# A change to a kernel

A Trainium2 kernel in Tile. Each change is traced through the code before it is run; then its result is given, and at the end why.

## The inputs

From the reference program:

~~~python
D_MODEL = 1024
BATCH = 1
SEQ = 512
DEPTH = 2
MEM_TOKENS = 256
GRID_W = 64
A_HEADS = 4
A_HEAD_DIM = D_MODEL // 8
A_WIDTH = A_HEADS * A_HEAD_DIM
A_CONV = 5
A_CHUNK = 128
B_HEADS = 8
B_HEAD_DIM = D_MODEL // 16
B_WIDTH = B_HEADS * B_HEAD_DIM
NA_ROWS = 8
NA_COLS = 16
C_HEADS = 8
C_HEAD_DIM = D_MODEL // 16
C_WIDTH = C_HEADS * 2 * C_HEAD_DIM
Q_BLOCK = 128
X_HEADS = 4
X_HEAD_DIM = D_MODEL // X_HEADS
FFN_HIDDEN = -(-8 * D_MODEL // (3 * 256)) * 256
ROPE_THETA = 10000.0
LN_EPS = 1e-5
DEEPNORM_ALPHA = (2 * DEPTH) ** 0.25
DEEPNORM_BETA = (8 * DEPTH) ** -0.25
N_EVEN = (DEPTH + 1) // 2
N_ODD = DEPTH // 2
EVEN_IN = 4 * A_WIDTH + 4 * A_HEADS + 3 * B_WIDTH
STATE_NEG = -1e30
kernel_name = 'hybrid_mlstm_natten_diffattn_encoder'
_drawn_inputs = setup_inputs
def setup_inputs(seed: int = 0) -> dict:
    key = jax.random.key(seed)
    ks = jax.random.split(key, 20)
    def nrm(kk, shape, scale):
        return jax.random.normal(kk, shape, jnp.float32) * scale
    x = nrm(ks[0], (BATCH, SEQ, D_MODEL), 1.0)
    mem = nrm(ks[1], (BATCH, MEM_TOKENS, D_MODEL), 1.0)
    even_w_in = nrm(ks[2], (N_EVEN, D_MODEL, EVEN_IN), D_MODEL ** -0.5)
    i_bias = nrm(ks[3], (N_EVEN, 2 * A_HEADS), 0.1)
    f_lin = jnp.linspace(3.0, 6.0, A_HEADS, dtype=jnp.float32)
    f_bias = jnp.concatenate([f_lin, f_lin])[None, :] + nrm(ks[4], (N_EVEN, 2 * A_HEADS), 0.1)
    even_gate_b = jnp.concatenate([i_bias, f_bias], axis=-1)
    even_conv_w = nrm(ks[5], (N_EVEN, A_CONV, 2 * A_WIDTH), A_CONV ** -0.5)
    even_rpb = nrm(ks[6], (N_EVEN, B_HEADS, 2 * NA_ROWS - 1, 2 * NA_COLS - 1), 0.02)
    even_w_out = nrm(ks[7], (N_EVEN, A_WIDTH + B_WIDTH, D_MODEL), (A_WIDTH + B_WIDTH) ** -0.5 * DEEPNORM_BETA)
    odd_w_in = nrm(ks[8], (N_ODD, D_MODEL, 3 * C_WIDTH), D_MODEL ** -0.5)
    odd_lambda = nrm(ks[9], (N_ODD, 4, C_HEAD_DIM), 0.1)
    odd_subln_g = 1.0 + nrm(ks[10], (N_ODD, 2 * C_HEAD_DIM), 0.02)
    odd_w_out = nrm(ks[11], (N_ODD, C_WIDTH, D_MODEL), C_WIDTH ** -0.5 * DEEPNORM_BETA)
    mem_wq = nrm(ks[12], (DEPTH, D_MODEL, D_MODEL), D_MODEL ** -0.5)
    mem_wkv = nrm(ks[13], (DEPTH, D_MODEL, 2 * D_MODEL), D_MODEL ** -0.5)
    mem_wo = nrm(ks[14], (DEPTH, D_MODEL, D_MODEL), D_MODEL ** -0.5 * DEEPNORM_BETA)
    ffn_w_gu = nrm(ks[15], (DEPTH, D_MODEL, 2 * FFN_HIDDEN), D_MODEL ** -0.5)
    ffn_w_down = nrm(ks[16], (DEPTH, FFN_HIDDEN, D_MODEL), FFN_HIDDEN ** -0.5 * DEEPNORM_BETA)
    ln_g = 1.0 + nrm(ks[17], (DEPTH, 3, D_MODEL), 0.02)
    ln_b = nrm(ks[18], (DEPTH, 3, D_MODEL), 0.02)
    return {'x': x, 'mem': mem, 'even_w_in': even_w_in, 'even_gate_b': even_gate_b,
            'even_conv_w': even_conv_w, 'even_rpb': even_rpb, 'even_w_out': even_w_out,
            'odd_w_in': odd_w_in, 'odd_lambda': odd_lambda, 'odd_subln_g': odd_subln_g,
            'odd_w_out': odd_w_out, 'mem_wq': mem_wq, 'mem_wkv': mem_wkv, 'mem_wo': mem_wo,
            'ffn_w_gu': ffn_w_gu, 'ffn_w_down': ffn_w_down, 'ln_g': ln_g, 'ln_b': ln_b}
def setup_inputs(seed=0):
    import zlib
    import numpy as np
    out = dict(_drawn_inputs(seed))
    spreads = {}
    factors = {'even_rpb': 55.82, 'odd_lambda': 8.0, 'odd_subln_g': 22.396}
    for name, (base, spread) in spreads.items():
        noise = np.random.default_rng([zlib.crc32(name.encode()), seed]).standard_normal(out[name].shape)
        drawn = base * np.exp(spread * noise) if base else spread * noise
        out[name] = __import__('jax').numpy.asarray(drawn.astype(out[name].dtype))
    for name, factor in factors.items():
        out[name] = (out[name] * factor).astype(out[name].dtype)
    return out
~~~

## The kernel

This version passes the check below. Parts that the changes do not touch are left out, as marked.

~~~python
import math
from contextlib import ExitStack
import numpy as np
import concourse.bass as bass
import concourse.tile as tile
from concourse import mybir
from concourse._compat import with_exitstack
F32 = mybir.dt.float32
F32R = mybir.dt.float32r
AF = mybir.ActivationFunctionType
ALU = mybir.AluOpType
AX = mybir.AxisListType
# ... lines 13 to 37 left out
class Trunk:
    def __init__(self, ctx, tc, a, stop=6):
# ... lines 40 to 43 left out
        self.pp = e(tc.tile_pool(name="pp", bufs=1, space=PSUM))
        self.cp = e(tc.tile_pool(name="cp", bufs=1))
        self.wp = e(tc.tile_pool(name="wp", bufs=1))
# ... lines 47 to 61 left out
        return self.pp.tile([P, 512], F32, tag=tag, bufs=4, name=self.nm(tag))
# ... lines 63 to 67 left out
        def new(tag, bufs=2, w=512, dt=F32):
            return pool.tile([P, w], dt, tag=tag, bufs=bufs, name=self.nm(tag))
        return new
    def small(self, w, bufs=4, tag="s"):
        return self.sp.tile([P, w], F32, tag=f"{tag}{w}", bufs=bufs, name=self.nm(f"{tag}{w}"))
    def job(self, gen):
        j = Job(gen)
        self.jobs.append(j)
        return j
# ... lines 77 to 87 left out
        at = max([self.clock + delay] + [s[0] + apart for s in self.soon])
# ... lines 89 to 102 left out
    def run(self, gen):
        return self.need(self.job(gen))
# ... lines 105 to 112 left out
        raw = self.wp.tile([P, 1024], F32, tag="raw", bufs=2, name=self.nm("raw"))
        hi = self.wp.tile([P, 1024], F32R, tag="whi", bufs=5, name=self.nm("whi"))
# ... lines 115 to 141 left out
    def tproj_halves(self, srcs):
        ws = [self.chunk(s) for s in srcs]
        banks = [self.bank("pj") for _ in srcs]
        for half in range(2):
            tk = slice(half * 256, (half + 1) * 256)
            for i, ((hi, lo), b) in enumerate(zip(ws, banks)):
                for k in range(KB):
                    c = slice(k * P, (k + 1) * P)
                    self.mm3(b[:, tk], hi[:, c], lo[:, c], self.xh[:, k, tk], self.xl[:, k, tk], k == 0, k == KB - 1)
# ... lines 151 to 153 left out
    def nproj(self, srcs, w, ntb, xh=None, xl=None, tag="pj", per=2, before=None):
        xh, xl = (xh, xl) if xh is not None else self.xk
        banks = [self.bank(tag) for _ in range(ntb)]
        for i, s in enumerate(srcs):
            if before:
                before(i)
            hi, lo = self.chunk(s, per * w)
            for t in range(ntb):
                for j in range(per):
                    k = per * i + j
                    c = slice(j * w, (j + 1) * w)
                    tk = slice(t * P, (t + 1) * P)
                    self.mm3(banks[t][:, :w], xh[k][:, tk], xl[k][:, tk], hi[:, c], lo[:, c], k == 0, k == KB - 1)
# ... lines 167 to 194 left out
    def outproj(self, parts, nk, wsrc, l, i, ready=()):
# ... lines 196 to 199 left out
        def mul(bank, t, i, ch):
            tk = slice(t * P, (t + 1) * P)
            for j in range(2):
                k = 2 * i + j
                c = slice(j * 512, (j + 1) * 512)
                self.mm3(bank, parts[k][0][:, tk], parts[k][1][:, tk], ch[0][:, c], ch[1][:, c], k == 0, k == nk - 1)
        def add(bank, t, h):
            x, st = res[t]
            c = x[:, h * 512:(h + 1) * 512]
            nc.vector.scalar_tensor_tensor(c, c, ALPHA, bank, ALU.mult, ALU.add)
            nc.vector.bn_stats(st[:, h, :], c)
        self.spare = "pj"
        def first_half():
            self.spare = "at"
            banks = [self.bank("pj") for _ in range(TB)]
            for i in range(nk // 2):
                while len(parts) < 2 * i + 2:
# ... lines 217 to 222 left out
        def second_half(pool):
            banks0 = self.need(half)
            for t in range(TB):
                x = pool.tile([P, D], F32, tag=f"x{t}", name=self.nm("x"))
                nc.sync.dma_start(x, self.xd[t * P:(t + 1) * P, :])
                res.append((x, self.sp.tile([P, 2, 6], F32, tag="st", bufs=4, name=self.nm("st"))))
# ... lines 229 to 258 left out
        half = self.job(first_half())
        return second_half
    def norm(self, t, x, st, gb, last, raw):
        nc = self.nc
        mv = self.small(2)
        nc.vector.bn_aggr(mv, st)
        rstd = self.small(1)
        self.rsqrt(rstd, mv[:, 1:2], 1.0)
        for h in range(2):
            c = slice(h * 512, (h + 1) * 512)
            nc.vector.scalar_tensor_tensor(x[:, c], x[:, c], mv[:, 0:1], gb[:, 0, c], ALU.subtract, ALU.mult)
# ... lines 270 to 285 left out
    def half(self):
        if not self.halves:
            t = [self.wp.tile([P, 1024], F32R, tag=tag, bufs=5, name=self.nm(tag)) for tag in ("whi", "wlo")]
            self.halves = [[x[:, u * 512:(u + 1) * 512] for x in t] for u in range(2)]
        return self.halves.pop(0)
# ... lines 291 to 316 left out
    def fast_units(self, units, T, new, tail, lead=6):
# ... lines 318 to 320 left out
        slots = []
        for i, n in enumerate(units):
            before = [(units[i - 1], p) for p in ("p3", "p4")] if i else []
            slots += [(n, "p1"), (n, "p5")] + before + [(n, p) for p in ("p7", "p6", "p2")]
# ... lines 325 to 390 left out
    def ffn(self, l):
        nc, a = self.nc, self.a
        parts, raws = [], []
        self.halves = []
        def slot(j, dt):
            return self.kvblk(dt) if 8 <= j < 16 else self.part(dt=dt)
        def split(pool, n):
            j = len(parts)
# ... lines 399 to 401 left out
            parts.append((hi, lo))
# ... lines 403 to 407 left out
        with self.phase("pre") as pre:
# ... lines 409 to 420 left out
                            r.append(p.tile([P, 1024], F32, tag="raw", bufs=2, name=self.nm("raw")))
# ... lines 422 to 429 left out
            with self.phase("down") as pool:
                self.fast_down(l, raws, parts, lambda: split(pool, 4), ready, pool)
    def fast_down(self, l, raws, parts, split, ready, pool):
# ... lines 433 to 439 left out
        def add(bank, t, h, first, done):
            x, st = res[t]
# ... lines 442 to 446 left out
            if done:
                nc.vector.bn_stats(st[:, h, :], c)
        def mul(bank, t, i, ch, first):
            tk = slice(t * P, (t + 1) * P)
            for j in range(2):
                k, c = 2 * i + j, slice(j * 512, (j + 1) * 512)
                hi, lo = parts[k]
                for n, (s, w) in enumerate(((hi, ch[0]), (hi, ch[1]), (lo, ch[0]))):
                    mm(bank, s[:, tk], w[:, c], start=first and j == n == 0, stop=j == 1 and n == 2,
                       skip_group_check=True)
        with self.phase("fast") as fp:
# ... lines 458 to 465 left out
                hi, lo = [self.wp.tile([P, 1024], F32R, tag=t, bufs=5, name=self.nm(t)) for t in ("whi", "wlo")]
# ... lines 467 to 470 left out
                r = self.wp.tile([P, 1024], F32, tag="raw", bufs=2, name=self.nm("raw"))
# ... lines 472 to 544 left out
            for i in range(5):
                while len(ready) <= i or len(parts) < 2 * i + 2:
# ... lines 547 to 550 left out
                if i == 1:
                    for t in range(TB):
                        x = pool.tile([P, D], F32, tag=f"x{t}", name=self.nm("x"))
                        nc.sync.dma_start(x, self.xd[t * P:(t + 1) * P, :])
                        res.append((x, self.sp.tile([P, 2, 6], F32, tag="st", bufs=4, name=self.nm("st"))))
# ... lines 556 to 559 left out
            for s, (p, c) in enumerate(steps):
                upto(s + (4 if s >= 15 else 3))
                for t in range(2):
                    for k in range(2):
                        (fh, fl), tk, wk = f[p, c][k], slice(t * P, (t + 1) * P), slice(k * 512, (k + 1) * 512)
                        hi, lo = w[p, c]
                        for n, (l_, r) in enumerate(((fh, hi), (fh, lo), (fl, hi))):
                            mm(out[p][t], l_[:, tk], r[:, wk], start=c == k == n == 0 and p in ("p1", "p5"),
# ... lines 568 to 595 left out
    def memory(self, new):
        nc, a = self.nc, self.a
        parts = [], []
        for g in range(2):
            r = self.wp.tile([P, 1024], F32, tag="raw", bufs=2, name=self.nm("raw"))
            nc.sync.dma_start(r, a["memT"][:, 4 * g:4 * g + 4, :].rearrange("p k m -> p (k m)"))
            for u in range(2):
                hi, lo = new(), new()
                self.split(r[:, u * 512:(u + 1) * 512], hi, lo, eng=nc.gpsimd)
                for p, x in zip(parts, (hi, lo)):
                    p.extend([x[:, :M], x[:, M:2 * M]])
        return parts
    def early_mem(self, mem):
        pairs = [[self.wp.tile([P, 1024], F32R, tag=t, bufs=5, name=self.nm("m" + t)) for t in ("whi", "wlo")]
                 for _ in range(2)]
        tiles = [x[:, u * 512:(u + 1) * 512] for p in pairs for u in range(2) for x in p]
        mem.extend(self.memory(lambda: tiles.pop(0)))
        yield 0.0
    def even_k(self, l, ks, mem, half):
        yield from self.cross_k(l, ks, mem, range(2 * half, 2 * half + 2))
    def even_v(self, l, vs, mem):
        yield from self.cross_v(l, vs, mem)
    def cross_k(self, l, ks, mem, heads=range(4)):
        for h in heads:
            kk = self.kvblk()
            for e in range(2):
                b = yield from self.tproj(self.a["wk"][l, 2 * h + e], *mem, n=M)
                self.nc.scalar.copy(kk[:, e * M:(e + 1) * M], b[:, :M])
            ks.append(kk)
    def cross_v(self, l, vs, mem, halves=range(2)):
        for h in halves:
            bs = yield from self.nproj([self.a["wv"][l, h, i] for i in range(4)], 512, MB, *mem)
            for b in bs:
                v = self.kvblk()
                self.nc.scalar.copy(v, b)
                vs.append(v)
    def cross(self, l, ks, vs):
        nc, a = self.nc, self.a
        qs, parts = [], []
        def project(j, b):
            hi, lo = new("q", 16, dt=F32R), new("q", 16, dt=F32R)
            self.split(b, hi, lo, 1.0 / 16.0)
            qs.append((hi, lo))
# ... lines 639 to 641 left out
        def load(h):
            kh, kl = new("k", 4, dt=F32R), new("k", 4, dt=F32R)
            self.split(ks[h], kh, kl, eng=nc.gpsimd)
            vp = None
            if h % 2 == 0:
                vp = []
                for v in vs[h:h + 2]:
                    p_ = new("v", 6, dt=F32R), new("v", 6, dt=F32R)
                    self.split(v, p_[0], p_[1], eng=nc.gpsimd)
                    vp.append(p_)
            loaded.append(((kh, kl), vp or loaded[-1][1]))
        loaded = []
        with self.phase("cross") as pool:
            new = self.tiles(pool)
            load(0)
            for j, b in enumerate(self.tproj_halves([a["wq"][l, j] for j in range(4)])):
                project(j, b)
            more = [self.job(projects(h)) for h in (2, 3)]
            second = self.outproj(parts, KB, a["wo"][l], l, 1)
            def scores(n):
                h, tp = n["h"], n["tp"]
                if tp == 0:
                    if h >= 2:
                        self.need(more[h - 2])
                    if h < 3:
                        load(h + 1)
                    n["head"] = {}
                else:
                    n["head"] = units[2 * h]["head"]
                kh, kl = loaded[h][0]
                sb = self.bank()
                for u in range(2):
                    tk = slice((2 * tp + u) * P, (2 * tp + u + 1) * P)
                    for e in range(2):
                        qh, ql = qs[2 * h + e]
                        c = slice(e * M, (e + 1) * M)
                        self.mm3(sb[:, u * M:(u + 1) * M], qh[:, tk], ql[:, tk], kh[:, c], kl[:, c], e == 0, e == 1)
                nm, sm = self.small(2), self.small(2)
                nc.vector.tensor_reduce(nm, sb.rearrange("p (u m) -> p u m", u=2), AX.X, ALU.max, negate=True)
                p = n["p"] = new("p", 4)
                for u in range(2):
                    c = slice(u * M, (u + 1) * M)
                    nc.scalar.activation(p[:, c], sb[:, c], AF.Exp, bias=nm[:, u:u + 1], accum_out=sm[:, u:u + 1])
                nc.vector.reciprocal(sm, sm)
                for u in range(2):
                    c = slice(u * M, (u + 1) * M)
                    nc.vector.tensor_scalar(p[:, c], p[:, c], sm[:, u:u + 1], None, ALU.mult)
            def turn(n):
                p, tp, hd = n["p"], n["tp"], n["head"]
                if tp == 0:
                    hd["pb"] = [self.bank() for _ in range(MB)]
                pb = hd["pb"]
                for u in range(2):
                    t = 2 * tp + u
                    for mb in range(MB):
                        nc.tensor.transpose(pb[mb][:, t * P:(t + 1) * P],
                                            p[:, u * M + mb * P:u * M + (mb + 1) * P], self.ident)
                if tp == 1:
                    hd["pt"] = []
                    for mb in range(MB):
                        hi, lo = new("pt", 6, dt=F32R), new("pt", 6, dt=F32R)
                        self.split(pb[mb], hi, lo)
                        hd["pt"].append((hi, lo))
            def mix(n):
                if n["tp"] == 0:
                    return
                h, pt, vp = n["h"], n["head"]["pt"], loaded[n["h"]][1]
                for e in range(2):
                    ob = self.bank()
                    c = slice((h % 2) * M + e * P, (h % 2) * M + (e + 1) * P)
                    for mb in range(MB):
                        self.mm3(ob, vp[mb][0][:, c], vp[mb][1][:, c], pt[mb][0], pt[mb][1], mb == 0, mb == MB - 1)
                    hi, lo = self.part(), self.part()
                    self.split(ob, hi, lo)
                    parts.append((hi, lo))
            units = [{"h": h, "tp": tp} for h in range(4) for tp in range(2)]
            self.pipe(units, [(scores, 0, 1.0), (mix, 3, 0.6), (turn, 2, 1.3)])
        with self.phase("ln") as pool:
            second(pool)
    def odd(self, l, mk, mv):
        nc, a = self.nc, self.a
        H = 8
        halves = (slice(0, 64), slice(64, 128))
        qs, ks, parts = [None] * (2 * H), [None] * (2 * H), []
        with self.phase("odd") as pool:
            tmp = self.tiles(pool)
            cos, sin = tmp("cos", 1), tmp("sin", 1)
# ... lines 729 to 734 stand in the diff
                for c in range(2):
                    lo, hi = slice(c * 64, c * 64 + 32), slice(c * 64 + 32, c * 64 + 64)
                    nc.sync.dma_start(sw[lo], raw[hi])
                    nc.sync.dma_start(sw[hi], raw[lo])
                nc.vector.tensor_tensor(m, b, cos, ALU.mult)
                nc.gpsimd.tensor_tensor(sw, sw, sin, ALU.mult)
                nc.gpsimd.tensor_tensor(m, m, sw, ALU.add)
                return m
            def project_q(h, b):
# ... lines 744 to 750 stand in the diff
                    nc.vector.scalar_tensor_tensor(q[o], m[s], 0.125, q[s].bitcast(F32), ALU.mult, ALU.subtract)
                self.later(h, 9.0, 1.2, *[f for c in range(2) for f in (lambda c=c: high(c), lambda c=c: low(c))])
            def project_k(h, b):
# ... lines 754 to 761 stand in the diff
                    s, (kh, kl) = halves[c], ks[2 * h + c]
                    nc.vector.tensor_tensor(kl[s], m[s], kh[s].bitcast(F32), ALU.subtract)
                self.later(h, 9.0, 1.2, *[f for c in range(2) for f in (lambda c=c: high(c), lambda c=c: low(c))])
            def projects(h):
                project_q(h, (yield from self.tproj(a["ow"][h])))
                project_k(h, (yield from self.tproj(a["ow"][H + h])))
            first = self.tproj_halves([a["ow"][0], a["ow"][H], a["ow"][1], a["ow"][H + 1]])
            for i, b in enumerate(first):
                (project_k if i % 2 else project_q)(i // 2, b)
                self.flush(i // 2)
            vs, mem = [], []
            for h in range(2):
                row = []
                for b in self.run(self.nproj([a["ov"][h, i] for i in range(4)], 512, TB, tag=("at", "pj")[h])):
                    v = tmp("v", 8)
                    nc.scalar.copy(v, b)
                    row.append(v)
                vs.append(row)
            self.lo_eng = nc.vector
            self.run(self.early_mem(mem))
            more = []
            for h in range(2, H):
# ... lines 784 to 795 stand in the diff
    def lambdas(self, lp):
        nc, a = self.nc, self.a
        lp = lp[:, :256]
        nc.sync.dma_start(lp, a["lam"].partition_broadcast(P))
        lv = lp.rearrange("p (a b d) -> p a b d", a=2, b=2)
        lm = self.small(2)
        nlam = self.cp.tile([P, 1], F32, name="nlam")
        nc.vector.tensor_tensor(lv[:, :, 0, :], lv[:, :, 0, :], lv[:, :, 1, :], ALU.mult)
        nc.vector.tensor_reduce(lm, lv[:, :, 0, :], AX.X, ALU.add)
        nc.scalar.activation(lm, lm, AF.Exp)
        nc.vector.scalar_tensor_tensor(nlam, lm[:, 1:2], LAM_INIT, lm[:, 0:1], ALU.subtract, ALU.subtract)
        gc = self.cp.tile([P, 1], F32, name="gcol")
# ... lines 808 to 814 stand in the diff
            if t == 2:
                before(h + 1)
            if t == 0:
                self.flush(h)
                n["head"] = {"ssq": self.small(4, 4)}
            else:
                n["head"] = units[h * TB]["head"]
            tk = slice(t * P, (t + 1) * P)
            nm, sm = self.small(2), self.small(2)
            rc = n["rc"] = self.small(2, 8, "rc")
# ... lines 825 to 833 stand in the diff
                ps.append(p)
            nc.vector.reciprocal(rc, sm)
            nc.vector.scalar_tensor_tensor(rc[:, 1:2], rc[:, 1:2], nlam, sm[:, 0:1], ALU.mult, ALU.mult)
            nc.vector.scalar_tensor_tensor(ps[0], ps[1], rc[:, 1:2], ps[0], ALU.mult, ALU.add)
        def turn(n):
            tb = self.bank()
            for j in range(TB):
                nc.tensor.transpose(tb[:, j * P:(j + 1) * P], n["p"][0][:, j * P:(j + 1) * P], self.ident)
            n["at"] = tmp("at", 2)
            nc.scalar.copy(n["at"], tb)
        def mix(n):
            h, t, hd = n["h"], n["t"], n["head"]
            tk = slice(t * P, (t + 1) * P)
            if t == 0:
                hd["on"] = tmp("on", 1)
                hd["ob"] = self.bank()
            ob, ssq = hd["ob"], hd["ssq"]
            for j in range(TB):
                nc.tensor.matmul(ob[:, tk], n["at"][:, j * P:(j + 1) * P], vs[h // 4][j][:, (h % 4) * P:(h % 4 + 1) * P],
                                 start=j == 0, stop=j == TB - 1)
            nc.scalar.activation(n["at"][:, :P], ob[:, tk], AF.Square, scale=n["rc"][:, 0:1],
                                 accum_out=ssq[:, t:t + 1])
            self.rsqrt(ssq[:, t:t + 1], ssq[:, t:t + 1], 1.0 / P)
        def norm(n):
            t, hd = n["t"], n["head"]
            tk = slice(t * P, (t + 1) * P)
            nc.vector.tensor_scalar(hd["on"][:, tk], hd["ob"][:, tk], hd["ssq"][:, t:t + 1], n["rc"][:, 0:1],
                                    ALU.mult, ALU.mult)
        def finish(n):
            if n["t"] < TB - 1:
                return
            on = n["head"]["on"]
            tb = self.bank(self.spare)
            for j in range(TB):
                nc.tensor.transpose(tb[:, j * P:(j + 1) * P], on[:, j * P:(j + 1) * P], self.ident)
            hi, lo = self.part(), self.part()
            nc.scalar.activation(hi, tb, AF.Copy, scale=gc)
            nc.vector.scalar_tensor_tensor(lo, tb, gc, hi.bitcast(F32), ALU.mult, ALU.subtract)
            parts.append((hi, lo))
        units = [{"h": h, "t": t} for h in range(H) for t in range(TB)]
        self.pipe(units, [(scores, 0, 1.0), (norm, 4, 0.0), (mix, 3, 1.4), (finish, 5, 0.0), (turn, 2, 1.3)],
                  lambda i: 1.05)
    def even(self, l, mk, mv):
        nc, a = self.nc, self.a
        A = 4
        with self.phase("even") as pool:
            def etile():
                return pool.tile([P, 1280], F32, tag="E", bufs=4, name=self.nm("E"))
            tmp = self.tiles(pool)
            cw = self.cp.tile([P, 8, 5], F32, name="cw")
            vx = []
            for b in self.run(self.nproj([a["ev"][k // 2, :, k % 2 * 512:][:, :512] for k in range(KB)], 512, TB, per=1,
                                       before=lambda k: self.load_xt(tmp, k))):
                v = self.part(A * 129, F32)
                vv = v.rearrange("p (h c) -> p h c", h=A)
                nc.gpsimd.memset(vv[:, :, 128:129], 1.0)
                nc.vector.tensor_copy(vv[:, :, :P], b.rearrange("p (h c) -> p h c", h=A))
                vx.append(v)
            osig = [self.part(dt=F32) for _ in range(TB)]
            G = self.small(64, 1)
            gbias = self.small(16, 1)
            for h in (1, 0):
                banks = self.run(self.nproj([a["eo"][h, i] for i in range(4)], 264, TB, tag="at" if h else "pj"))
                if h == 1:
                    nc.sync.dma_start(gbias, a["gate_b"].partition_broadcast(P))
                for t in range(TB):
                    w = 264 if h == 0 else 248
                    if h == 1:
                        nc.vector.tensor_tensor(G[:, t * 16:(t + 1) * 16], banks[t][:, 248:264], gbias, ALU.add)
                    nc.scalar.activation(osig[t][:, h * 264:h * 264 + w], banks[t][:, :w], AF.Sigmoid)
                if h == 1:
                    F, X = self.forget_logs(G)
                    nc.sync.dma_start(cw, a["conv"])
            def project(j):
                b = yield from self.tproj(a["eqk"][j])
                r, acc = tmp("t"), tmp("qk", 18)
                nc.scalar.copy(r, b)
                nc.vector.tensor_scalar(acc, b, cw[:, j, 2:3], None, ALU.mult)
                for i in (0, 1, 3, 4):
                    sh = i - 2
# ... lines 914 to 917 left out
            parts = []
            qk = [[self.job(project(h)), self.job(project(A + h))] for h in range(A)]
# ... lines 920 to 926 left out
            bv = [tmp("qk", 18) for _ in range(7)]
            def project_v():
                for j in range(4):
                    t_ = tiled((yield from self.tproj(a["ebv"][j])), tmp("t"))
# ... lines 931 to 939 left out
            def project_b(hp):
                for i in range(2):
                    bqk[2 * hp + i] = tiled((yield from self.tproj(a["ebqk"][4 * i + hp])), tmp("qk", 18))
            mem = []
            bjobs = [self.job(g) for g in (project_v(), project_b(0), project_b(1), self.early_mem(mem), project_b(2))]
            kv = [self.job(g) for g in (self.even_k(l, mk, mem, 0), project_b(3), self.even_k(l, mk, mem, 1),
                                        self.even_v(l, mv, mem))]
            second = self.outproj(parts, KB, a["eout"], l, 0)
            self.mlstm_heads(qk, vx, osig, U, enm, mrow, etile, tmp, parts)
            for j in bjobs:
                self.need(j)
            self.natten(bqk, bv, etile, tmp, parts, lambda hp: self.need(kv[1]) if hp == 3 else None)
# ... lines 952 to 970 left out
    def gate_sums(self, G, F, X, etile):
# ... lines 972 to 1027 left out
        before = self.small(2)
        nc.vector.tensor_copy(before[:R], mb[:R, :2])
        for d in range(2):
            nc.vector.tensor_scalar(rows[d], rows[d], before[:R, d:d + 1], None, ALU.max)
# ... lines 1032 to 1040 left out
    def mlstm_heads(self, qk, vx, osig, U, enm, mrow, etile, tmp, parts):
# ... lines 1042 to 1045 left out
        def scores(n):
            h, j = n["h"], n["t"]
            if j == 0:
# ... lines 1049 to 1052 left out
                for d in range(2):
                    m, g = tmp("m", 4), tmp("g")
# ... lines 1055 to 1077 left out
            sb = self.bank()
            nc.tensor.matmul(sb, hd["k"][:, dg], hd["q"], start=True, stop=True)
            for d in range(2):
                ls = slice(j * P, S) if d == 0 else slice(0, (j + 1) * P)
                e_ = E[d][:, off[d][j]:off[d][j] + ls.stop - ls.start]
                nc.vector.scalar_tensor_tensor(e_, sb[:, ls], P ** -0.5, e_, ALU.mult, ALU.mult)
# ... lines 1084 to 1101 left out
        def turn(n):
# ... lines 1103 to 1106 left out
            if t == TB - 1:
                hi, lo = self.part(), self.part()
                self.split(hd["o"], hi, lo)
                parts.append((hi, lo))
        units = [{"h": h, "t": t} for h in range(A) for t in range(TB)]
        self.pipe(units, [(scores, 0, 2.6), (mix, 5, 2.6), (turn, 6, 0.0)])
    def natten(self, bqk, bv, etile, tmp, parts, before):
        nc, a = self.nc, self.a
        def scores(n):
            hp, g = n["h"], n["g"]
            if g == 0:
                before(hp)
# ... lines 1119 to 1127 left out
            sb = [self.bank(), self.bank()]
            for u in range(2):
                rows = slice(u * 64, u * 64 + 64)
                nc.tensor.matmul(sb[u][:, :256], q[rows, g * P:(g + 1) * P], k[rows, k0 * 64:k0 * 64 + 256],
                                 start=True, stop=True)
            p, nm = tmp("g"), self.small(2)
            n["p"], bias, sm = p, n["head"]["bias"][g], n["head"]["sm"]
            for u in range(2):
                c = slice(u * 256, u * 256 + 256)
                nc.vector.scalar_tensor_tensor(p[:, c], sb[u][:, :256], 0.125, bias[:, c], ALU.mult, ALU.add)
# ... lines 1138 to 1142 left out
        def turn(n):
# ... lines 1144 to 1146 left out
            n["pt"] = tmp("m", 4)
            nc.scalar.copy(n["pt"], tb)
        def mix(n):
# ... lines 1150 to 1159 left out
            if g == 3:
                on, sm = tmp("t"), hd["sm"]
                hd["on"] = on
                nc.vector.reciprocal(sm, sm)
                nc.vector.tensor_tensor(on.rearrange("p (g u d) -> p u g d", g=4, u=2),
# ... lines 1165 to 1167 left out
        def finish(n):
            if n["g"] < 3:
                return
            on = n["head"]["on"]
            tb = self.bank()
            for g in range(4):
                nc.tensor.transpose(tb[:, g * P:(g + 1) * P], on[:, g * P:(g + 1) * P], self.ident)
# ... lines 1175 to 1177 left out
            parts.append((hi, lo))
# ... lines 1179 to 1181 left out
def tile_encoder_trunk(ctx: ExitStack, tc: tile.TileContext, a, stop=6):
    t = Trunk(ctx, tc, a, stop)
    t.start()
    for l in range(2):
        mk, mv = [], []
        (t.odd if l else t.even)(l, mk, mv)
        t.cross(l, mk, mv)
# ... lines 1189 to 1218 left out
def layouts(i):
    ew, ow = i["even_w_in"][0], i["odd_w_in"][0]
    kv, gu = i["mem_wkv"], i["ffn_w_gu"]
    return {
        "x": i["x"][0], "xT": _features_first(i["x"][0]), "memT": _features_first(i["mem"][0]),
# ... lines 1224 to 1249 left out
~~~

## The check

Each version is built for the chip and then run in the instruction-level simulator with its race detector on. The run must end, and the outputs must be finite and agree with the reference within bounds. A version can fail by a data race, a semaphore race, a deadlock, NaN or inf, wrong values, a read of memory that it has not written, or a refusal by the build. The simulator fills memory that was never written with NaN and refuses most reads of bytes that still belong to an earlier tile. Tile gives a tile its slot at its first write; tiles of one tag take their slots in the order in which the code first writes them, while other ready work may be reordered; a deadlock over slots is found when the kernel is built.

## Change 1, to the kernel above

~~~diff
--- before.py
+++ after.py
@@ -729,6 +729,12 @@
             nc.sync.dma_start(cos, a["rope"][0])
             nc.sync.dma_start(sin, a["rope"][1])
             nlam, gc = self.lambdas(tmp("raw", 1))
+            low_k = [[tmp(f"kl{i}{c}", 1, dt=F32R) for c in range(2)] for i in range(2)]
+            zero = tmp("on", 1)
+            nc.gpsimd.memset(zero, 0.0)
+            for kl in low_k:
+                for c in range(2):
+                    nc.vector.tensor_copy(kl[c][halves[1 - c]], zero[halves[1 - c]])
             def rope(b):
                 raw, sw, m = tmp("raw", 1), tmp("sw"), tmp("m")
                 nc.scalar.copy(raw, b)
@@ -744,7 +750,7 @@
                 m = rope(b)
                 def high(c):
                     s = halves[c]
-                    qs[2 * h + c] = tmp("st", 14, dt=F32R)
+                    qs[2 * h + c] = tmp("st", 10, dt=F32R)
                     nc.scalar.activation(qs[2 * h + c][s], m[s], AF.Copy, scale=0.125)
                 def low(c):
                     s, o, q = halves[c], halves[1 - c], qs[2 * h + c]
@@ -754,8 +760,8 @@
                 m = rope(b)
                 def high(c):
                     s = halves[c]
-                    kh = tmp("st", 14, dt=F32R)
-                    ks[2 * h + c] = kh, (tmp("st", 14, dt=F32R) if c == 0 else ks[2 * h][1])
+                    kh = tmp("st", 10, dt=F32R)
+                    ks[2 * h + c] = kh, low_k[h % 2][c]
                     for r in (s, halves[1 - c]):
                         nc.scalar.copy(kh[r], m[s])
                 def low(c):
@@ -784,12 +790,13 @@
                 more.append(self.job(projects(h)))
                 if h < 6:
                     self.job(self.cross_k(l, mk, mem, [h - 2]))
-            self.job(self.cross_v(l, mv, mem))
+                else:
+                    self.job(self.cross_v(l, mv, mem, [h - 6]))
             second = self.outproj(parts, KB, a["oout"], l, 0)
             def before(h):
                 if 2 <= h < H:
                     self.need(more[h - 2])
-            self.diff_heads(H, before, qs, ks, vs, nlam, gc, tmp, parts, halves)
+            self.diff_heads(H, before, qs, ks, vs, nlam, gc, tmp, parts)
             self.lo_eng = nc.vector
         with self.phase("ln") as pool:
             second(pool)
@@ -808,7 +815,7 @@
         nc.sync.dma_start(gc, a["subg"])
         nc.vector.tensor_scalar(gc, gc, 1.0 - LAM_INIT, None, ALU.mult)
         return nlam, gc
-    def diff_heads(self, H, before, qs, ks, vs, nlam, gc, tmp, parts, halves):
+    def diff_heads(self, H, before, qs, ks, vs, nlam, gc, tmp, parts):
         nc = self.nc
         def scores(n):
             h, t = n["h"], n["t"]
@@ -825,9 +832,9 @@
             ps = n["p"] = []
             for c in range(2):
                 sb = self.bank()
-                q, (kh, kl), s = qs[2 * h + c], ks[2 * h + c], halves[c]
+                q, (kh, kl) = qs[2 * h + c], ks[2 * h + c]
                 nc.tensor.matmul(sb, q[:, tk], kh, start=True, stop=False)
-                nc.tensor.matmul(sb, q[s, tk], kl[s], start=False, stop=True)
+                nc.tensor.matmul(sb, q[:, tk], kl, start=False, stop=True)
                 nc.vector.tensor_reduce(nm[:, c:c + 1], sb, AX.X, ALU.max, negate=True)
                 p = tmp(f"p{c}", 3 - c)
                 nc.scalar.activation(p, sb, AF.Exp, bias=nm[:, c:c + 1], accum_out=sm[:, c:c + 1])
~~~

### Trace

1. The diff by hunk.
 - 729: four F32R tiles `low_k[i][c]`, tags `kl00` to `kl11`, one slot each, [128, 512]; a `zero` tile under tag `on`; a memset and four half-tile copies.
 - 744 and 754: tag `st` goes from 14 slots to 10; the low part of k goes to `low_k[h % 2][c]` instead of a fresh `st` tile.
 - 784: `cross_v` is split into two jobs, one behind head 6's projections and one behind head 7's; `halves` leaves the `diff_heads` call.
 - 808 and 825: the signature loses `halves`; the second score matmul contracts 128 rows instead of 64.

2. Does the wider product have the same value? `high` puts q's high part in `qs[...][s]`, and `low` puts the low part in rows `o`. `kh` holds `m[s]` in both halves through `for r in (s, halves[1 - c])`. The first matmul therefore gives qh·kh + ql·kh. The second adds qh·kl from rows `s` and ql times rows `halves[1 - c]` of `kl`. With zeros there it adds qh·kl only, as `q[s, tk], kl[s]` did. Both operands span 128 partitions and the output stays 512 fp32 columns, one PSUM bank, with `start=True` then `start=False`. The value holds if the zeros hold.

3. Who writes each half of `kl` before the first read? For c = 0, `tensor_copy(kl[0][64:128], zero[64:128])` writes the upper half and `low(0)` writes `kl[0:64]`. For c = 1 the copy covers 0:64 and `low(1)` covers 64:128. The loop visits both `low_k[0]` and `low_k[1]`, so heads 0 and 1 find zeros, and no later write touches the zero half because `low` writes only `kl[s]`. Every byte has a writer, and q's other half is finite because `low` in `project_q` writes `q[o]`. The F32R tiles are written by VectorE, the engine that also wrote the old low tiles; the copies have one input with the same start quadrant as the output, so no two-input quadrant rule applies.

4. Does `zero` collide with `tmp("on", 1)` in `mix`? `zero` is first written here, in the code before any unit, and last read by the four copies. The first `hd["on"]` is written in `norm` much later, and the single slot is released after those copies. Both tiles are the default 512 wide. The memset runs on GpSimd into SBUF, and the copies depend on it through tile accesses that Tile orders with semaphores. No later reader of `zero` exists.

5. Space: `st` gives back 4 × 2048 = 8192 bytes per partition, and four `kl` tiles take 4 × 2048 = 8192. `on` existed already. The sum does not change.

6. Can ten `st` slots hold? A head now takes four: two q, two kh. Heads 0 and 1 fill tiles 0 to 7. Head 2 takes 8 and 9 for q, and tiles 10 and 11 for kh reuse slots of head 0. In general the kh of head h + 2 waits for slots of head h, and the q of head h + 2 waits for slots of head h − 1. Head 7's kh are tiles 30 and 31, taking slots of head 5. Each tile is obtained and written in the same `high`, so the order of first writes follows the code.

7. The sharper question: `low_k[h % 2]` is one persistent tile, so `low` of head h + 2 must be traced after the last `scores` of head h. Were it traced sooner, the read would be ordered after the new write, giving a wrong value, and with step 6 a possible cycle through the kh slot. `pipe` and `job` stepping are left out, so the order is estimated from what is printed.

8. Work sizes: a `tproj` is 8 × 3 products of 512 columns, so a head's projections are 48. `cross_k` for one head is two `tproj` at 256 columns, equal to 24. A half of `cross_v` is 2 banks × 8 × 3 = 48 at 512 columns. The job order is projections 2, `cross_k` 0, ..., projections 5, `cross_k` 3, projections 6, `cross_v` 0, projections 7, `cross_v` 1. Per full unit the weights are 1.0 + 1.4 + 1.3 = 3.7, and at 1.05 that reads as about 3.9 units of filler or more, with one 512-column product near 0.216. Four units then carry 15.5 or more, against the 72 products (15.6) of one head's projections plus `cross_k`.

9. First trip: units 0 to 3 are head 0, and the early ones lack turn and mix, so filler by the end of unit 3 is near 1.05 + 1.05 + 2.4 + 3.9 = 8.4. Projections of head 2 need 10.4, and the k result is their second half, so `project_k(2, ...)` falls in about unit 4, after head 0's fourth `scores`; `self.later(h, 9.0, ...)` delays `low` further. Middle trip, head 4: projections end near 2 × 15.6 + 10.4 = 41.6, while head 2 is scored in units 8 to 11. The order holds, with the 9.0 delay.

10. Last trip: with the old job order, projections of head 7 would end near 83.2, and head 5 is scored in units 20 to 23. With `cross_v` half 0 before them the end moves to about 93.6. The forced points do not pull it earlier: `before(h + 1)` runs at t == 2 of head h, so it demands head 7 only in unit 26, and `self.flush(h)` at t == 0 of head h comes after all of head h − 2. The split adds spacing ahead of head 7.

11. Once trace order is right, the VectorE write of `kl[s]` against head h's TensorE reads is a write after read on one tile, and Tile adds that wait. Matmul completion, not queue order, raises it.

12. Does the `cross_v` split change the results? `[h - 6]` gives 0 then 1, so `mv` gets half 0's banks and then half 1's, in the same order. `kvblk` calls keep their order behind the four `cross_k`. The last reader of `mem` is still the last job before `outproj`'s `half`. Two `pj` banks at a time out of four are held, as before.

13. Is `halves` still used in `diff_heads`? The printed body has only the replaced lines; `odd` keeps its own. The loop names `kl` and `c` in `odd` do not leak, since `low` unpacks its own `kl` and the lambdas bind `c=c`.

14. Weighing: nothing certain fails. The riskiest access is `kl[s]` of head h + 2 over head h's tile; the line that closes it is `self.job(self.cross_v(l, mv, mem, [h - 6]))` with the 9.0 delay, as far as the unseen filler follows the printed weights. The forecast is a pass, the remaining doubt being a deadlock or wrong values from that tile being overtaken.

Verdict before the run: it passes the check (chance of passing: 82 in 100).

### Result

The version passed the check.

## Why change 1 passed

A near version deadlocked:

~~~text
DeadlockException: Deadlock detected!
Tile st_1882_10366 (needed by I-10367, InstTensorCopy from kernel.py::766) is waiting for a slot of tag 'st' of pool 'odd_1422' (bufs=10); all of that tag's slots are held by st_1767_9870, st_1772_9907, st_1782_9947, st_1792_9991, st_1822_10117, st_1830_10158, st_1840_10198, st_1849_10241, st_1862_10288, st_1868_10319.
Tile at_1930_10561 (needed by I-10562, InstMatmult from kernel.py::847) is waiting for a slot of tag 'at' of pool 'pp' (bufs=4); all of that tag's slots are held by at_1902_10440, at_1904_10446, at_1917_10509, at_1919_10515.
[cut]
~~~

From that version to this one:

~~~diff
--- before.py
+++ after.py
@@ -791,5 +791,6 @@
                 if h < 6:
                     self.job(self.cross_k(l, mk, mem, [h - 2]))
-            self.job(self.cross_v(l, mv, mem))
+                else:
+                    self.job(self.cross_v(l, mv, mem, [h - 6]))
             second = self.outproj(parts, KB, a["oout"], l, 0)
             def before(h):
~~~

The fragile place is the `st` ring. With `tmp("st", 10, dt=F32R)` and four tiles a head, the first `kh` of head h needs a slot of head h − 2, so the last reader of one of that head's tiles must not be stuck behind it. Ahead of head 7 the line that keeps this true is `self.job(self.cross_v(l, mv, mem, [h - 6]))`: half 0 of `cross_v` stands between the projections of heads 6 and 7, so fewer of head 5's `scores` are traced behind that `kh`.

The near version queues `cross_v` only after head 7, which is the only difference. Head 7's projections then end near 83.2 instead of 93.6, so its first `kh` is traced sooner, with more of head 5's `scores` (units 20 to 23) still to come.

Its message fits. `st_1882_10366` is wanted by `InstTensorCopy`, the copy into `kh`, and the ten holders group as 4 + 4 + 2: heads 5 and 6 whole and head 7's q, likely. The second score matmul reads `kl`, which `low` of head 7 rewrites from that `kh`, so `at` banks stay held, the transpose in `turn` gets none, and head 5's remaining scores never free a slot. The rule comes from the message and the stated slot order: a first write waits for the slot, and the slot's last reader must not be stuck behind it. The deadlock is found in the build, so nothing of it reaches a chip.

The trace in hindsight. Step 10 decided it, with step 6: tiles 30 and 31 need slots of head 5, and the split moves head 7's end from 83.2 to 93.6. The recounts hold: 83.2 against 93.6, units 20 to 23 for head 5.

Step 14 is borne out in "The riskiest access is `kl[s]`": the near run stops at an `st` slot, needed by the copy into `kh`, from which `low` then writes the `kl` that head 5's scores still read. Step 6 had already named that slot.

Steps 7 to 10 rest on left-out pacing in `pipe`, `job` and `later`. The pass settles the slots in the build and the zero halves of `kl`, not whether the low part of head h + 2 overtakes head h's in the shared tile; the chip was not run.

To carry over. When a slot count is cut for tiles that background jobs write ahead of their readers, count which head's slots each new first write needs, and check that the order of the jobs leaves a last reader of those slots that is not stuck behind that write.
